# A change to a kernel

A Trainium2 kernel in raw Bass. Each change is traced through the code before it is run; then its result is given, and at the end why.

## The inputs

From the reference program:

~~~python
D_MODEL = 1024
BATCH = 1
SEQ = 256
DEPTH = 1
HEAD_DIM = 64
N_HEADS_A = D_MODEL // (2 * HEAD_DIM)
N_HEADS_B = D_MODEL // (2 * HEAD_DIM)
WIDTH_A = N_HEADS_A * HEAD_DIM
WIDTH_B = N_HEADS_B * HEAD_DIM
MIX_WIDTH = WIDTH_A + WIDTH_B
N_IDX_HEADS = 8
IDX_DIM = 64
TOPK_MAX = 256
D_FF = 2816
N_BUCKETS = 32
MAX_DISTANCE = 128
SPARSE_BLOCK = 32
SB_BLOCK = 128
N_SUBLAYERS = 3
N_MOD = 3 * N_SUBLAYERS
EPS = 1e-6
IN_SIZES = [WIDTH_A, WIDTH_A, WIDTH_A, N_IDX_HEADS * IDX_DIM, IDX_DIM, N_IDX_HEADS,
            WIDTH_B, WIDTH_B, WIDTH_B]
IN_COLS = sum(IN_SIZES)
IN_SPLITS = list(np.cumsum(IN_SIZES)[:-1])
FOURIER_GROUPS = 4
FOURIER_WIDTH = D_MODEL // 2
FOURIER_GROUP_DIM = FOURIER_WIDTH // FOURIER_GROUPS
MLA_HEADS = 8
QK_NOPE_DIM = 64
QK_ROPE_DIM = 32
V_HEAD_DIM = (D_MODEL // 2) // MLA_HEADS
Q_LORA_RANK = 384
KV_LORA_RANK = 256
Q_BLOCK = 128
ROPE_THETA = 10000.0
NORM_EPS = 1e-6
N_ADA = 9
SPLIT_1 = FOURIER_WIDTH
SPLIT_2 = SPLIT_1 + Q_LORA_RANK
def setup_inputs(seed=0):
    out = dict(first_inputs(seed))
    for name, value in second_inputs(seed + 1).items():
        if name != "x":
            out[name + "_2"] = value
    return out
def setup_inputs(seed=0):
    import zlib
    import numpy as np
    out = dict(_drawn_inputs(seed))
    spreads = {}
    factors = {'g_out_a': 5.218,
     'g_out_b': 5.179,
     'ada_b_2': 4.914,
     'ffn1_norm_2': 8.0,
     'mix_norm_2': 8.0,
     'q_norm_2': 8.0,
     'w_q_up_2': 8.0,
     'kv_norm_2': 8.0,
     'w_kv_up_2': 3.713,
     'w_mla_out_2': 3.765,
     'ffn2_norm_2': 55.033,
     'final_norm_2': 8.753}
    for name, (base, spread) in spreads.items():
        noise = np.random.default_rng([zlib.crc32(name.encode()), seed]).standard_normal(out[name].shape)
        drawn = base * np.exp(spread * noise) if base else spread * noise
        out[name] = __import__('jax').numpy.asarray(drawn.astype(out[name].dtype))
    for name, factor in factors.items():
        out[name] = (out[name] * factor).astype(out[name].dtype)
    return out
~~~

## The kernel

This version passes the check below. Parts that the changes do not touch are left out, as marked.

~~~python
from contextlib import ExitStack
import concourse.bass as bass
from concourse import mybir
F32 = mybir.dt.float32
F32R = mybir.dt.float32r
I32 = mybir.dt.int32
ALU = mybir.AluOpType
ACT = mybir.ActivationFunctionType
AX = mybir.AxisListType
P = 128
D = 1024
S = 256
T = S // P
KD = D // P
F = 2816
FC = 256
NC = F // FC
NB = 512
PIECE = 2048
# ... lines 20 to 23 left out
CAUSAL = 384
# ... lines 25 to 38 left out
def program(nc, a, out):
    ctx = ExitStack()
    with ctx:
        def sb(name, shape, dt=F32):
            return ctx.enter_context(nc.sbuf_tensor(name, shape, dt))
        def sem(name):
            return ctx.enter_context(nc.semaphore(name))
        x_res = sb("x_res", [P, T, D])
        y_row = sb("y_row", [P, T, D])
# ... lines 48 to 55 stand in the diff
        sil = sb("sil", [P, 2, S])
        h_act = sb("h_act", [P, 2, S])
        hT_hi = sb("hT_hi", [P, 2, S], F32R)
        hT_lo = sb("hT_lo", [P, 2, S], F32R)
        gate = sb("gate", [P, 2, D])
        arena_at = -(-nc.sbuf_base // 32) * 32
        arena = sb("arena", [P, ARENA])
        assert nc.sbuf_base == arena_at + 4 * ARENA
        e_hi = nc.alloc_sbuf_tensor_at("e_hi", [P, PIECE], F32R, offset=arena_at + 4 * 14336).ap()
# ... lines 65 to 70 left out
        ident = sb("ident", [P, P])
        ones = sb("ones", [P, P])
        tri = sb("tri", [P, P])
        vec_rows = sb("vec_rows", [P, 2, P])
        vec_col = sb("vec_col", [P, 2, P])
        mod_col = sb("mod_col", [P, 6, 2, KD])
        c_in = sb("c_in", [P, 2, KD])
        c_act = sb("c_act", [P, 2, KD])
        stat = sb("stat", [P, 64])
        minus_half = sb("minus_half", [P, 4])
        angle = sb("angle", [P, T, 16])
        trig = sb("trig", [P, 6, T, 16])
        pos_i = sb("pos_i", [P, T], I32)
        pos_f = sb("pos_f", [P, T])
        freq = sb("freq", [P, 16])
        gki = sb("gki", [P, DH])
        ps = ctx.enter_context(nc.psum_tensor("ps", [P, 8, NB], F32))
# ... lines 88 to 150 left out
        w_used = [sem(f"w_used{s}") for s in range(4)]
# ... lines 152 to 165 left out
        first_sum, shift_mm, last_row = map(sem, ["first_sum", "shift_mm", "last_row"])
        first_loaded = [sem(f"first_loaded{i}") for i in range(KD)]
# ... lines 168 to 181 left out
        n_tr = sem("n_tr")
        n_ready = sem("n_ready")
        n_act = sem("n_act")
        h_half = sem("h_half")
        n_hi = sem("n_hi")
        n_lo = sem("n_lo")
        h_done = sem("h_done")
        silu_done = sem("silu_done")
        h_ready = sem("h_ready")
# ... lines 191 to 196 stand in the diff
        grp_out = sem("grp_out")
        out_stored = sem("out_stored")
        sp_settled = sem("sp_settled")
        ki_ready, ki_tr, kiT_ready = map(sem, ["ki_ready", "ki_tr", "kiT_ready"])
        idx_mm, idx_relu, idx_acc = map(sem, ["idx_mm", "idx_relu", "idx_acc"])
        score_causal, sel_ready, mask_ready = map(sem, ["score_causal", "sel_ready", "mask_ready"])
        z_mm, z_out, z_ln, u_ready, u_masked = map(sem, ["z_mm", "z_out", "z_ln", "u_ready", "u_masked"])
        r_mm, r_out, loga_ready, a_exp, a_masked, ob_mm, ob_out = map(
            sem, ["r_mm", "r_out", "loga_ready", "a_exp", "a_masked", "ob_mm", "ob_out"])
        l_mm, l_out, lmax_ready, p_exp, p_tr, pT_out, oa_mm, oa_out = map(
# ... lines 207 to 210 left out
        dft_loaded, cu_mm, cu_out, f_mm, f_out, f_hi, f_lo = map(
            sem, ["dft_loaded", "cu_mm", "cu_out", "f_mm", "f_out", "f_hi", "f_lo"])
        trig_arg, trig_done, trig_ready = map(sem, ["trig_arg", "trig_done", "trig_ready"])
        lat_sq, lat_ready, lat_tr, lat_out, lat_hi, lat_lo = map(
            sem, ["lat_sq", "lat_ready", "lat_tr", "lat_out", "lat_hi", "lat_lo"])
        up_out, qk_ready, qk_tr, qkT_out = map(sem, ["up_out", "qk_ready", "qk_tr", "qkT_out"])
        qkT_odd = sem("qkT_odd")
        ya_out, yb_out = map(sem, ["ya_out", "yb_out"])
        s_mm, smax_ready, s_exp, s_tr, sT_out, om_mm, om_out = map(
            sem, ["s_mm", "smax_ready", "s_exp", "s_tr", "sT_out", "om_mm", "om_out"])
        omT_mm, omT_out, omT_hi, omT_lo = map(sem, ["omT_mm", "omT_out", "omT_hi", "omT_lo"])
        top_found, top_taken, o_ready, ob_ready = map(sem, ["top_found", "top_taken", "o_ready", "ob_ready"])
        SMALL = 16 * 13
        VECS = (104, 101)
        A0 = {"F0": 0, "M1": NC, "F1": NC + 6, "F2": 2 * NC + 6, "M2": 3 * NC + 6, "F3": 3 * NC + 14}
        B0 = {"F0": 0, "M1": NC, "F1": NC + 6, "F2": 2 * NC + 6, "M2": 3 * NC + 6, "F3": 3 * NC + 15}
        D0 = {"F0": 0, "M1": NC - 1, "F1": NC + 5, "F2": 2 * NC + 4, "M2": 3 * NC + 3, "F3": 3 * NC + 10}
        STAGES = ["F0", "M1", "F1", "F2", "M2", "F3"]
        FIRST_B = {"F0": SLOT_B, "F1": SLOT_B, "F2": SLOT_B, "F3": SLOT_D}
        FFN = ["F0", "F1", "F2", "F3"]
# ... lines 231 to 236 left out
        NORM = {"F0": 0, "M1": 1, "F1": 2, "F2": 3, "M2": 4, "F3": 5, "end": 6}
# ... lines 238 to 285 left out
        AFTER = {"F0": "M1", "M1": "F1", "F1": "F2", "F2": "M2", "M2": "F3", "F3": "end"}
        POST = {"F0": 0, "M1": 1, "F1": 2}
        RMS = [f"F0 {t}" for t in range(T)]
        for stage, after in AFTER.items():
            if stage == "M1":
                RMS += ["index keys", "M1 out b", "M1 out a"]
# ... lines 292 to 295 left out
        PAIRS = KD // 2
# ... lines 297 to 299 left out
        def act_norms(f):
            return sum(g not in ("F0", "O1", "O2") for g in NORMS[:NORMS.index(f)])
        def n_base(f):
            return 2 * (TRB[f] - len(ON_ACT) * act_norms(f))
        def cols_ready(e, f, t, pair):
            pairs = [(u, p) for u in range(T) for p in range(PAIRS)]
            if f != "F0" and (t, pair) in ON_ACT:
                e.wait_ge(n_act, 2 * (len(ON_ACT) * act_norms(f) + ON_ACT.index((t, pair)) + 1))
# ... lines 308 to 310 left out
            e.wait_ge(n_ready, n_base(f) + 2 * (pairs.index((t, pair)) + 1))
# ... lines 312 to 315 left out
        def hi(s, n=PIECE):
            return e_hi[:, 0:n] if s == SLOT_E else w_hi[:, s, 0:n]
        def lo(s, n=PIECE):
            return e_lo[:, 0:n] if s == SLOT_E else w_lo[:, s, 0:n]
# ... lines 320 to 323 left out
        def wait(e, s, v):
            if not (isinstance(v, int) and v <= 0):
                e.wait_ge(s, v)
        def gate_up(f, half, c):
            first = isinstance(c, int) and c == 0
            if half:
                if first:
                    return FIRST_B[f], B0[f] if FIRST_B[f] == SLOT_B else D0[f]
                return SLOT_B, c + (B0[f] if FIRST_B[f] == SLOT_B else B0[f] - 1)
# ... lines 333 to 338 stand in the diff
            return SLOT_D, c + (D0[f] if FIRST_B[f] == SLOT_B else D0[f] + 1)
        def piece2(name):
            i = ORDER2.index(name)
            s = SLOTS2[i]
            base = {SLOT_A: A0["M2"], SLOT_B: B0["M2"], SLOT_D: D0["M2"], SLOT_E: STAGES.index("M2")}[s]
            return s, base + SLOTS2[:i].count(s)
        SEQ1 = [(0, 0), (1, 0), "ki"] + [(half, g) for g in range(1, 7) for half in (1, 0)] + ["out 1 0", "out 1 1", "out 0 0", "out 0 1"]
        SLOTS1 = [SLOT_E, SLOT_B] + [(SLOT_A, SLOT_D, SLOT_B)[i % 3] for i in range(len(SEQ1) - 2)]
        def seq1(what):
            i = SEQ1.index(what)
            s = SLOTS1[i]
            base = {SLOT_A: A0["M1"], SLOT_B: B0["M1"], SLOT_D: D0["M1"], SLOT_E: STAGES.index("M1")}[s]
# ... lines 351 to 354 left out
        out1 = {(h, n): seq1(f"out {h} {n}") for h in range(2) for n in range(2)}
        kv_up = piece2("kv_up")
        def used(e, piece):
            e.wait_ge(w_used[piece[0]], piece[1] + 1)
        OUT0 = {"F0": 0, "M1": 3, "F1": 5, "F2": 8, "M2": 11, "F3": 13}
        last_out = {f: {1: down_piece(f, NC - 1)} for f in FFN}
        last_out["M1"] = {n: out1[0, n] for n in range(2)}
# ... lines 362 to 364 left out
        def x_junk(half):
            return sil[:].rearrange("p t n -> p (t n)") if half == 0 else gate[:, 0, 0:NB]
        prob4 = prob.rearrange("p a (b n) -> p (a b) n", n=NB)
        def rms_ready(e, name):
            e.wait_ge(rms_done, RMS.index(name) + 1)
        PT_DVE = [1, 2]
        def probs_ready(e, h):
            if h in PT_DVE:
                e.wait_ge(pT_dve, PT_DVE.index(h) + 1)
            else:
                e.wait_ge(pT_out, [g for g in range(H) if g not in PT_DVE].index(h) + 1)
        def output_ready(e, stage, t, n):
            if t == 0 or (stage[0] == "F" and n == 0):
                e.wait_ge(out_bank, OUT0[stage] + 2 * t + n + 1)
            else:
                used(e, last_out[stage][n])
        block = ctx.enter_context(nc.Block())
        @block.sync
        def _(sp):
            def raw_free(s, use):
                wait(sp, lo_ready[s], use)
# ... lines 386 to 406 left out
            def load_down(f, c):
# ... lines 408 to 411 left out
                for j in range(2):
                    sp.dma_start(dst[:, j], src[:, bass.ds(c * 2 + j, 1), :].rearrange("p a n -> p (a n)")
                                 if not isinstance(c, int) else src[:, c * 2 + j, :]).then_inc(raw_loaded[s], 16)
            def load_ada(f, half, j):
# ... lines 416 to 419 left out
                wait(sp, ada_done[half], j + n_ada[f])
                settle(j)
                sp.dma_start(ada_raw[:, half, 0:n], src[:, bass.ds(j, 1), c0:c0 + n].rearrange("p a n -> p (a n)")
                             if not isinstance(j, int) else src[:, j, c0:c0 + n]).then_inc(ada_loaded[half], 16)
            def ffn_loads(f, next_e, next_b):
# ... lines 425 to 430 left out
                wait(sp, h_done, 2 * NORM[f])
# ... lines 432 to 455 left out
            sp.dma_start(c_in[:, 0, :], a["c"].rearrange("a (p j) -> (a p) j", j=KD)).then_inc(c_loaded, 16)
            sp.dma_start(c_in[:, 1, :], a["c_2"].rearrange("a (p j) -> (a p) j", j=KD)).then_inc(c_loaded, 16)
# ... lines 458 to 481 left out
            sp.wait_ge(first_sum, SUMMED.index(5) + 1)
# ... lines 483 to 548 left out
        def _(pool):
# ... lines 550 to 556 left out
            def rms(name, dst, ss, s, v, more=None):
                pool.wait_ge(s, v)
                if more is None:
                    pool.tensor_scalar(ss, ss, EPS, None, ALU.add).then_inc(pool_step, 1)
                else:
                    pool.tensor_scalar(ss, ss, more, EPS, ALU.add, ALU.add).then_inc(pool_step, 1)
# ... lines 563 to 621 left out
        def _(act):
            copy = lambda o, i: act.activation(o, i, ACT.Copy)
            def split_hi(s, use, n=PIECE):
                act.wait_ge(raw_loaded[s], use * 32 + 32)
                wait(act, w_used[s], use)
                copy(hi(s, n), raw(s, n)).then_inc(hi_ready[s], 1)
            def norm_square(f, t):
# ... lines 629 to 632 left out
                for n in range(2):
                    act.wait_ge(h_done if n else h_half, 2 * NORM[f] - 1 + t)
                    cols = slice(n * NB, (n + 1) * NB)
                    act.activation(y_row[:, t, cols], x_res[:, t, cols], ACT.Square, scale=D ** -0.5,
                                   accum_out=stat[:, 2 * n + t:2 * n + t + 1]).then_inc(sq_done, 1)
            def norm_hi(f, t, pairs):
                for j in pairs:
                    cols = slice(t * P, (t + 1) * P)
                    if f != "F0" and (t, j) in ON_ACT:
                        act.wait_ge(n_tr, TRB[f] + PAIRS * t + j + 1)
                        for i in range(2):
                            k = 2 * j + i
                            act.activation(nT[:, k, cols], ps[:, norm_bank(f, t, j), i * P:(i + 1) * P], ACT.Identity,
                                           scale=mod_col[:, NORM[f], 0, k:k + 1], bias=mod_col[:, NORM[f], 1, k:k + 1]).then_inc(n_act, 1)
                    cols_ready(act, f, t, j)
                    copy(nT_hi[:, 2 * j:2 * j + 2, cols], nT[:, 2 * j:2 * j + 2, cols]).then_inc(n_hi, 1)
# ... lines 649 to 653 left out
            def boundary(stage, then=lambda: None):
# ... lines 655 to 658 left out
                if stage in POST:
                    output_squares(stage, 1)
                if f == "end":
                    norm_square(f, 1)
                    return
                norm_hi(f, 0, range(2))
                norm_square(f, 1)
                norm_hi(f, 0, range(2, PAIRS))
                then()
# ... lines 668 to 687 stand in the diff
                i = FFN.index(f)
                act.wait_ge(row_mm, STAGES.index(f) + 1)
                act.activation(sil[:, 0, :], ps[:, 0, 0:FC], ACT.Silu).then_inc(row_silu, 1)
                used(act, gate_up(f, 1, 0))
                act.activation(sil[:, 1, :], ps[:, 1, 0:FC], ACT.Silu).then_inc(silu_done, 1)
            def ffn(f, next_e=None, next_b=None, n=PIECE):
                row_silu_out(f)
                split_hi(*gate_up(f, 1, 1))
                body(f, 1)
                with act.Fori(2, NC - 1) as c:
                    body(f, c)
                body(f, NC - 1, extra=next_e and (*next_e, n))
                act.wait_ge(h_ready, NC * (FFN.index(f) + 1))
                copy(nT_hi[:, 0:2, :], h_act[:]).then_inc(ht_hi, 1)
                if next_b:
                    split_hi(*next_b, n)
            act.wait_ge(c_loaded, 32)
            act.activation(c_act[:], c_in[:], ACT.Silu).then_inc(c_ready, 1)
# ... lines 706 to 719 left out
            for h in range(H):
                act.wait_ge(toe_mm, h + 1)
                copy(toe_bc[:, h, :], ps[:, h % 4, 0:CAUSAL]).then_inc(toe_sb, 1)
# ... lines 723 to 725 left out
            split_hi(*gate_up("F0", 0, 0))
            norm_hi("F0", 0, range(1))
            split_hi(*gate_up("F0", 1, 0))
            norm_hi("F0", 0, range(1, PAIRS))
            split_hi(*gate_up("F0", 0, 1))
# ... lines 731 to 738 left out
            def row_group(g, i):
                used(act, piece1(0 if g else 1, g))
                for t in range(T):
                    copy(v_row[:, i, t, :], ps[:, 2 * (g % 2) + t, :]).then_inc(grp_out, 1)
            def out_square(half, i, t, s):
                act.wait_ge(s, t + 1)
                wait(act, osq_done, 2 * i + t - 1)
# ... lines 746 to 760 left out
            split_hi(*piece1(0, 3))
            transposed_group(2, TQB)
            split_hi(*piece1(1, 4))
            split_hi(*piece1(0, 4))
            transposed_group(3, TKB)
            split_hi(*piece1(1, 5))
            split_hi(*piece1(0, 5))
# ... lines 768 to 777 left out
            split_hi(*piece1(1, 6))
            split_hi(*piece1(0, 6))
            transposed_group(5, TQA)
            split_hi(*out1[1, 0])
            act.wait_ge(loga_ready, 1)
            act.activation(z_sb[:], z_sb[:], ACT.Exp).then_inc(a_exp, 1)
            for h in range(H):
                if h == 4:
                    split_hi(*out1[1, 1])
                for t in range(T):
                    act.wait_ge(lmax_ready, h + 1)
                    cols = slice(0, S) if t else slice(S, CAUSAL)
                    act.activation(u_sb[:, h, cols], u_sb[:, h, cols], ACT.Exp,
# ... lines 791 to 793 left out
            for h in range(H):
                if h == H - 1:
                    for j in range(2):
                        act.wait_ge(n_ready, n_base("O1") + 2 * j + 2)
                        copy(nT_hi[:, 4 + 2 * j:6 + 2 * j, :], ob_T[:, 2 * j:2 * j + 2, :]).then_inc(n_hi, 1)
                if h in PT_DVE:
                    out_square(1, 0, PT_DVE.index(h), ob_out)
                else:
                    act.wait_ge(p_tr, h + 1)
                    copy(e_sb[:, h, :], ps[:, 6 + h % 2, 0:CAUSAL]).then_inc(pT_out, 1)
# ... lines 804 to 813 stand in the diff
            ffn("F1", gate_up("F2", 0, 0), gate_up("F2", 1, 0))
            boundary("F1", lambda: split_hi(*gate_up("F2", 0, 1)))
            ffn("F2", piece2("q 0"), piece2("q 1"), 4 * QL)
            def hi2(name):
                split_hi(*piece2(name), {"q": 4 * QL, "kv": 4 * (KVL + ROPE), "q_up": 3 * QL}.get(name.split()[0], PIECE))
            boundary("F2", lambda: hi2("kv 0"))
            def group_done(name):
                s, use = piece2(name + " 1")
                act.wait_ge(w_used[s], use + 1)
            def row_out(name, bank, dst, n):
                group_done(name)
                for t in range(T):
                    copy(dst[:, t], ps[:, bank + t, 0:n]).then_inc(grp_out, 1)
# ... lines 827 to 836 left out
            for t in range(T):
                wait(act, lat_sq, 2 * t)
# ... lines 839 to 850 left out
            copy(hT_hi[:], h_act[:]).then_inc(lat_hi, 1)
            copy(xq_hi, nT[:, 0:3, :]).then_inc(lat_hi, 1)
            hi2("g1 0")
            for g in range(4):
                act.wait_ge(cu_mm, g + 1)
                copy(cu[:, g, :], ps[:, 4 + g, :]).then_inc(cu_out, 1)
            hi2("q_up 0")
            gate_group(0)
            used(act, kv_up)
            for t in range(T):
                for n in range(2):
                    copy(kv_row[:, t, n * NB:(n + 1) * NB], ps[:, 4 + 2 * t + n, :]).then_inc(up_out, 1)
# ... lines 863 to 869 left out
            copy(fr_hi, nT[:, 4:8, :]).then_inc(f_hi, 1)
# ... lines 871 to 890 left out
            copy(om_hi, omT).then_inc(omT_hi, 1)
            hi2("mla 1")
            hi2("out 0 0")
            def y_hi(j):
                act.wait_ge(n_ready, n_base("O2") + 2 * j + 2)
                copy(nT_hi[:, 2 * j:2 * j + 2, :], nT[:, 2 * j:2 * j + 2, :]).then_inc(n_hi, 1)
# ... lines 897 to 910 left out
        def _(dve):
# ... lines 912 to 916 left out
            def split_lo(s, use, n=PIECE):
                dve.wait_ge(hi_ready[s], use + 1)
                dve.tensor_tensor(lo(s, n), raw(s, n), hi(s, n).bitcast(F32), ALU.subtract).then_inc(lo_ready[s], 1)
# ... lines 920 to 922 left out
            def norm_cols(f, t, pair):
                cols = mod_col[:, NORM[f]]
                dve.wait_ge(n_tr, TRB[f] + PAIRS * t + pair + 1)
                for i in range(2):
                    k = 2 * pair + i
                    dve.tensor_scalar(nT[:, k, t * P:(t + 1) * P], ps[:, norm_bank(f, t, pair), i * P:(i + 1) * P],
                                      cols[:, 0, k:k + 1], cols[:, 1, k:k + 1], ALU.mult, ALU.add).then_inc(n_ready, 1)
            def norm_lo(f, t, pair):
                k, c = slice(2 * pair, 2 * pair + 2), slice(t * P, (t + 1) * P)
                dve.wait_ge(n_hi, TRB[f] + PAIRS * t + pair + 1)
                dve.tensor_tensor(nT_lo[:, k, c], nT[:, k, c], nT_hi[:, k, c].bitcast(F32), ALU.subtract).then_inc(n_lo, 1)
# ... lines 934 to 936 left out
            def fold_all(group):
                f = group.split()[0]
                for half in range(len(ada_steps[f])):
                    dve.wait_ge(ada_done[half], n_ada[f] + KD)
# ... lines 941 to 945 left out
            def mods_out(f):
                dve.wait_ge(fold_mm, FOLDS.index(f) + 1)
                for i, (_, blk, m, r) in enumerate(fold_cols.get(f, [])):
                    kind = 1 if m % 3 == 0 else 0
                    for a in range(P // Q):
                        rows = slice(a * Q, (a + 1) * Q)
                        last = dve.tensor_tensor(mod_col[rows, r, kind, :], ps[rows, fold_bank(f), i * Q + a:(i + 1) * Q:P // Q],
                                                 vec_col[rows, blk, KD * m:KD * m + KD], ALU.add)
                    link(last)
                    if not kind:
                        g = gain_at.get(r, (0, 72))
                        link(dve.scalar_tensor_tensor(mod_col[:, r, 0, :], mod_col[:, r, 0, :], 1.0,
                                                      vec_col[:, g[0], g[1]:g[1] + KD], ALU.add, ALU.mult))
            def gate_out(group, i):
# ... lines 960 to 962 left out
                dve.wait_ge(fold_mm, FOLDS.index(group) + 1)
                dve.wait_ge(gate_vecs, 16 * n_vecs[f])
                link(dve.tensor_tensor(v, ps[0:Q, gate_bank(group), i * Q:(i + 1) * Q], gate_in[:, 0, i, :], ALU.add))
# ... lines 966 to 973 left out
            def ada(f, half, j):
                if half >= len(ada_steps[f]):
                    return
                _, _, n, blk = ada_steps[f][half]
                dve.wait_ge(ada_loaded[half], j * 16 + 16 * (n_ada[f] + 1))
                acc = mod_acc[:, half, 0:n]
                if isinstance(j, int):
                    dve.tensor_scalar(acc, ada_raw[:, half, 0:n], c_act[:, blk, 0:1], None, ALU.mult).then_inc(ada_done[half], 1)
                else:
                    dve.wait_ge(ada_done[half], j + n_ada[f])
                    dve.scalar_tensor_tensor(acc, ada_raw[:, half, 0:n], c_act[:, blk, bass.ds(j, 1)], acc, ALU.mult, ALU.add)\
# ... lines 985 to 1007 stand in the diff
                i = FFN.index(f)
                wait(dve, ht_lo, NC * i)
                dve.wait_ge(row_silu, i + 1)
                dve.tensor_tensor(h_act[:, 0, :], ps[:, 0, FC:2 * FC], sil[:, 0, :], ALU.mult)
                dve.wait_ge(silu_done, NC * i + 1)
                dve.tensor_tensor(h_act[:, 1, :], ps[:, 1, FC:2 * FC], sil[:, 1, :], ALU.mult).then_inc(h_ready, 1)
            def ffn(f, next_e=None):
                split_lo(*gate_up(f, 0, 1))
                row_h(f)
                split_lo(*gate_up(f, 1, 1))
                if f == "F0":
                    dve.wait_ge(toe_stored, 16)
                body(f, 1, mods=True)
                with dve.Fori(2, KD + 1) as c:
                    body(f, c, mods=True)
                body(f, NC - 2, hook=lambda: fold_all(f))
                body(f, NC - 1, hook=lambda: outs(f), extra=next_e)
                dve.wait_ge(ht_hi, NC * (FFN.index(f) + 1))
                dve.tensor_tensor(nT_lo[:, 0:2, :], h_act[:], nT_hi[:, 0:2, :].bitcast(F32), ALU.subtract).then_inc(ht_lo, 1)
            def gated(stage, t, n):
# ... lines 1028 to 1033 left out
                cols = slice(n * NB, (n + 1) * NB)
                return dve.tensor_tensor(y_row[:, t, cols], ps[:, output_at(stage, t) + n, :], gate[:, gate_uses[stage][0], cols], ALU.mult)
            def updated(stage, t):
                if stage in POST:
                    rms_ready(dve, f"post {stage} {t}")
                for n in range(2):
                    v = slice(n * NB, (n + 1) * NB)
                    if stage in POST:
                        last = dve.scalar_tensor_tensor(x_res[:, t, v], y_row[:, t, v], stat[:, 10 + t:11 + t], x_res[:, t, v],
                                                        ALU.mult, ALU.add)
                    else:
                        last = dve.tensor_tensor(x_res[:, t, v], x_res[:, t, v], y_row[:, t, v], ALU.add)
                    last.then_inc(h_done if n else h_half, 1)
            def boundary(stage, next_b=None):
# ... lines 1048 to 1053 left out
                if f == "end":
# ... lines 1055 to 1087 left out
            def first_piece(i, acc):
                m, q = FIRST[i]
                for row in range(2):
# ... lines 1091 to 1098 left out
                    if row == 0:
                        dve.wait_ge(first_sum, SUMMED.index(i))
# ... lines 1101 to 1148 left out
            dve.tensor_reduce(stat[:, 12:14], ki2[:, :, 0:DH], AX.X, ALU.add).then_inc(ki_sq, 1)
# ... lines 1150 to 1161 left out
            for h in range(H):
                dve.wait_ge(idx_relu, h + 1)
                for t in (1, 0):
                    cols = slice(0, S) if t else slice(S, CAUSAL)
                    w = wi[:, t * H + h:t * H + h + 1]
                    if h == 0:
                        dve.tensor_scalar(score[:, cols], relu[:, 0, cols], w, None, ALU.mult).then_inc(idx_acc, 1)
                    else:
                        dve.wait_ge(idx_acc, 2 * h)
                        dve.scalar_tensor_tensor(score[:, cols], relu[:, h % 4, cols], w, score[:, cols],
                                                 ALU.mult, ALU.add).then_inc(idx_acc, 1)
            def topk(first, last):
                for r in range(first, last):
                    for t in (1, 0):
                        cols = slice(0, S) if t else slice(S, CAUSAL)
                        src = score if r == 0 else work
                        dve.max(stat[:, 48 + 8 * t:56 + 8 * t], src[:, cols]).then_inc(top_found, 1)
                    for t in (1, 0):
                        cols = slice(0, S) if t else slice(S, CAUSAL)
                        src = score if r == 0 else work
                        dve.wait_ge(top_found, 2 * r + 2 - t)
                        dve.match_replace(out=work[:, cols], in_to_replace=stat[:, 48 + 8 * t:56 + 8 * t],
                                          in_values=src[:, cols], imm_value=DONE).then_inc(top_taken, 1)
# ... lines 1185 to 1202 left out
            for half in range(2):
                heads = slice(HALF * half, HALF * half + HALF)
                dve.scalar_tensor_tensor(e_sb[:, heads], z_sb[:, heads], 0.0, e_sb[:, heads], ALU.max, ALU.add).then_inc(u_ready, 1)
# ... lines 1206 to 1212 left out
            for h in range(H):
# ... lines 1214 to 1217 left out
                for t in range(T):
                    cols = slice(0, S) if t else slice(S, CAUSAL)
# ... lines 1220 to 1303 left out
            dve.tensor_tensor(hT_lo[:], h_act[:], hT_hi[:].bitcast(F32), ALU.subtract).then_inc(lat_lo, 1)
# ... lines 1305 to 1339 left out
            dve.wait_ge(w_used[s], use + 1)
# ... lines 1341 to 1388 left out
            def gate_ya(n):
                s, use = piece2(f"fourier {n}")
                dve.wait_ge(w_used[s], use + 1)
# ... lines 1392 to 1394 left out
            def gate_yb(n):
                s, use = piece2(f"mla {n}")
                dve.wait_ge(w_used[s], use + 1)
# ... lines 1398 to 1401 left out
                dve.tensor_tensor(v, v, sig[:, :, n * NB:(n + 1) * NB], ALU.add).then_inc(yb_out, 1)
# ... lines 1403 to 1418 left out
            def y_lo(j):
                dve.wait_ge(n_hi, TRB["O2"] + j + 1)
                k = slice(2 * j, 2 * j + 2)
                dve.tensor_tensor(nT_lo[:, k, :], nT[:, k, :], nT_hi[:, k, :].bitcast(F32), ALU.subtract).then_inc(n_lo, 1)
# ... lines 1423 to 1445 left out
        def _(pe):
            def mm3(o, xh, xl, wh, wl, start, stop):
                pe.matmul(o, xh, wh, start=start, stop=False, skip_group_check=True)
                pe.matmul(o, xh, wl, start=False, stop=False, skip_group_check=True)
                return pe.matmul(o, xl, wh, start=False, stop=stop, skip_group_check=True)
# ... lines 1451 to 1462 left out
            def norm_waits(first_norm, tiles, kk):
                if first_norm is not None and kk % 2 == 0:
                    pe.wait_ge(n_lo, TRB[first_norm] + PAIRS * max(tiles) + kk // 2 + 1)
            def row_group(s, out_banks, n, first_norm=None, k_at=None, nk=4, x=None, start=None, stop=None, tiles=range(T), ks=None):
                for k in ks or range(nk):
                    kk = k_at + k
                    norm_waits(first_norm, tiles, kk)
                    for t in tiles:
                        xh, xl = x or (nT_hi, nT_lo)
                        last = mm3(out_banks[t], xh[:, kk, t * P:(t + 1) * P], xl[:, kk, t * P:(t + 1) * P],
                                   hi(s)[:, k * n:(k + 1) * n], lo(s)[:, k * n:(k + 1) * n],
                                   start=(k == 0 and bool(start)), stop=(k == nk - 1 and bool(stop)))
                return last
            def col_group(s, half, bank, first_norm=None, first_half=0):
                for k in range(4):
                    kk = 4 * half + k
                    norm_waits(first_norm, range(T), kk)
                    for i in range(4):
                        o = ps[:, bank + i // 2, (i % 2) * S:(i % 2 + 1) * S]
                        cols = slice(k * NB + i * P, k * NB + (i + 1) * P)
                        pe.matmul(o, hi(s)[:, cols], nT_hi[:, kk, :], start=(half == first_half and k == 0 and i % 2 == 0),
                                  stop=False, skip_group_check=True)
                        pe.matmul(o, hi(s)[:, cols], nT_lo[:, kk, :], start=False, stop=False, skip_group_check=True)
                        last = pe.matmul(o, lo(s)[:, cols], nT_hi[:, kk, :], start=False,
                                         stop=(half != first_half and k == 3), skip_group_check=True)
                return last
# ... lines 1489 to 1519 stand in the diff
                (s0, use0), (s1, use1) = down_piece(f, NC - 2), down_piece(f, NC - 1)
                for t in range(T):
                    weights(s0, use0)
                    pe.wait_ge(ht_lo, NC - 1 + i)
                    for j in range(2):
                        for n in range(2):
                            last = down_tile(s0, hT_hi, hT_lo, t, j, n, False, False)
                    if t:
                        last.then_inc(w_used[s0], 1)
                    weights(s1, use1)
                    pe.wait_ge(ht_lo, NC + i)
                    for n in range(2):
                        for j in range(2):
                            last = down_tile(s1, nT_hi, nT_lo, t, j, n, False, j == 1)
                        last.then_inc(w_used[s1] if t and n else out_bank, 1)
            def first_rows(f, pieces, n, banks):
                for t in range(T):
                    if f != "F0" and t == 0:
                        norm_transposes(f, t)
                    for half, (s, use) in enumerate(pieces):
                        weights(s, use)
                        o = [ps[:, b, 0:n] for b in banks]
                        if t:
                            row_group(s, o, n, f, 4 * half, start=(half == 0), stop=(half == 1), tiles=(t,)).then_inc(w_used[s], 1)
# ... lines 1544 to 1553 left out
            def row_transposes(f):
                pe.wait_ge(h_ready, NC * FFN.index(f) + 1)
                for j in range(2):
                    for t in range(T):
                        last = pe.transpose(ps[:, 0, j * S + t * P:j * S + (t + 1) * P], h_act[:, t, j * P:(j + 1) * P], ident[:])
                last.then_inc(row_tr, 1)
            def sum_folds(f):
                pe.wait_ge(folded, FOLDS.index(f) + 1)
                n = len(fold_cols.get(f, []))
                if n:
                    last = pe.matmul(ps[:, fold_bank(f), 0:n * Q], pick,
                                     folds[:, 0:n, :].rearrange("p n r -> p (n r)"), start=True, stop=True)
                for i in fold_gates.get(f, []):
                    last = pe.matmul(ps[0:Q, gate_bank(f), i * Q:(i + 1) * Q], gate_folds[:, i, :], pick[:, 0:Q], start=True, stop=True)
                last.then_inc(fold_mm, 1)
            def ffn(f):
                first_rows(f, [gate_up(f, half, 0) for half in range(2)], NB, (0, 1))
# ... lines 1571 to 1578 stand in the diff
            for h in range(H):
                if h >= 4:
                    pe.wait_ge(toe_sb, h - 3)
                pe.matmul(ps[:, h % 4, 0:CAUSAL], rel_bc[0:BUCKETS, h, :], onehot[0:BUCKETS, :], start=True, stop=True)\
                    .then_inc(toe_mm, 1)
            def shift_piece(i):
                m, q = FIRST[i]
                pe.wait_ge(first_loaded[i], 16)
                for row in range(2):
                    for k in range(KD):
                        at = row * D + k * P
                        last = pe.matmul(ps[:, 0, k:k + 1], first_at[i][:, at:at + P], c_act[:, 0, 2 * q + row:2 * q + row + 1],
                                         start=(i == ON_PE[0] and row == 0 and k == 0), stop=(i == ON_PE[1] and row == 1),
                                         skip_group_check=True)
# ... lines 1593 to 1602 left out
            sum_folds("shift")
# ... lines 1604 to 1606 left out
            sum_folds("scale")
            ffn("F0")
            def group_free(g):
                wait(pe, grp_out, 2 * (g - 1))
            def group_half(g, half, first_norm=None):
                s, use = piece1(half, g)
                weights(s, use)
                col_group(s, half, 2 * (g % 2), first_norm, 1 if g >= KI else 0).then_inc(w_used[s], 1)
            def value_half(g, half):
                s, use = piece1(half, g)
                weights(s, use)
                row_group(s, [ps[:, 2 * (g % 2) + t, :] for t in range(T)], NB, None, 4 * half,
                          start=(half == 1), stop=(half == 0)).then_inc(w_used[s], 1)
# ... lines 1620 to 1623 left out
            for k in range(KD):
# ... lines 1625 to 1628 left out
            last.then_inc(w_used[ki_piece[0]], 1)
# ... lines 1630 to 1641 left out
            for h in range(H):
# ... lines 1643 to 1647 left out
                pe.matmul(ps[:, 4 + h % 4, S:CAUSAL], q[:, 0:P], k[:, 0:P], start=True, stop=True,
                          skip_group_check=True).then_inc(idx_mm, 1)
# ... lines 1650 to 1656 left out
            for h in range(H):
# ... lines 1658 to 1663 left out
                pe.matmul(ps[:, 4 + h % 4, S:CAUSAL], k[:, P:S], q[:, P:S], start=True, stop=True,
                          skip_group_check=True).then_inc(z_mm, 1)
# ... lines 1666 to 1669 left out
            for h in range(H):
# ... lines 1671 to 1678 left out
                pe.matmul(b[:, P:S], ones[:], e_sb[:, h, S:CAUSAL], start=False, stop=True,
                          skip_group_check=True).then_inc(r_mm, 1)
            def logits(heads):
                for h in heads:
# ... lines 1683 to 1688 left out
                    pe.matmul(ps[:, 4 + h % 4, S:CAUSAL], q[:, 0:P], k[:, 0:P], start=True, stop=True,
                              skip_group_check=True).then_inc(l_mm, 1)
# ... lines 1691 to 1738 left out
            row_group(s0, banks[0], NB, None, 4, start=True).then_inc(w_used[s0], 1)
# ... lines 1740 to 1742 left out
            row_group(s1, banks[1], NB, None, 4, start=True).then_inc(w_used[s1], 1)
            pe.wait_ge(n_lo, TRB["O1"] + 4)
            for t in range(T):
                for n, (s, use) in enumerate((out1[0, 0], out1[0, 1])):
                    weights(s, use)
                    row_group(s, banks[n], NB, None, 0, stop=True, tiles=(t,)).then_inc(w_used[s] if t else out_bank, 1)
            ffn("F1")
            ffn("F2")
            def half2(name, n, banks, first_norm=None):
# ... lines 1752 to 1754 left out
                row_group(s, [ps[:, b, 0:n] for b in banks], n, first_norm, 4 * h, start=(h == 0), stop=(h == 1))\
                    .then_inc(w_used[s], 1)
# ... lines 1757 to 1783 left out
            for t in range(T):
                for n in range(2):
                    for k in range(2):
                        s = kv_up[0]
                        cols = slice(k * D + n * NB, k * D + (n + 1) * NB)
                        last = mm3(ps[:, 4 + 2 * t + n, :], hT_hi[:, k, t * P:(t + 1) * P], hT_lo[:, k, t * P:(t + 1) * P],
                                   hi(s)[:, cols], lo(s)[:, cols], start=(k == 0), stop=(k == 1))
            last.then_inc(w_used[kv_up[0]], 1)
# ... lines 1792 to 1794 left out
            for n in range(2):
                s, use = piece2(f"q_up {n}")
                weights(s, use)
                row_group(s, [ps[:, 4 + 2 * t + n, 0:QL] for t in range(T)], QL, None, 0, nk=3, x=(xq_hi, xq_lo),
                          start=True, stop=True).then_inc(w_used[s], 1)
# ... lines 1800 to 1833 left out
            def weighted(h):
                pe.wait_ge(sT_out, h + 1)
                for t in range(T):
                    for k in range(2):
                        last = pe.matmul(ps[:, 2 + t, h * DH:(h + 1) * DH], probT[:, h % 2, k * S + t * P:k * S + (t + 1) * P],
                                         kv_row[:, k, h * P + QK:(h + 1) * P], start=(k == 0), stop=(k == 1),
                                         skip_group_check=True)
                last.then_inc(om_mm, 1)
            def gate_rows(k):
# ... lines 1843 to 1845 left out
                if k == 3:
                    last.then_inc(w_used[s], 1)
# ... lines 1848 to 1867 left out
            def linear2(name, banks, x, ks=range(4)):
# ... lines 1869 to 1871 left out
                if 3 in ks:
                    last.then_inc(w_used[s], 1)
# ... lines 1874 to 1904 left out
            for n in range(2):
                s, use = piece2(f"out 0 {n}")
                weights(s, use)
                row_group(s, banks[n], NB, None, 0, start=True).then_inc(w_used[s], 1)
# ... lines 1909 to 1911 left out
            for t in range(T):
                for n in range(2):
                    s, use = piece2(f"out 1 {n}")
                    weights(s, use)
                    row_group(s, banks[n], NB, None, 4, stop=True, tiles=(t,)).then_inc(w_used[s] if t else out_bank, 1)
# ... lines 1917 to 1955 left out
~~~

## The check

Each version is built for the chip and then run in the instruction-level simulator with its race detector on. The run must end, and the outputs must be finite and agree with the reference within bounds. A version can fail by a data race, a semaphore race, a deadlock, NaN or inf, wrong values, a read of memory that it has not written, or a refusal by the build. The simulator fills memory that was never written with NaN and refuses most reads of bytes that still belong to an earlier tile.

## Change 1, to the kernel above

~~~diff
--- before.py
+++ after.py
@@ -48,8 +48,8 @@
         nT_at = -(-nc.sbuf_base // 32) * 32
         nT = sb("nT", [P, KD, S])
         assert nc.sbuf_base == nT_at + 4 * KD * S
-        nT_hi = sb("nT_hi", [P, KD, S], F32R)
-        nT_lo = sb("nT_lo", [P, KD, S], F32R)
+        nT_both = sb("nT_both", [P, KD, 2, S], F32R)
+        nT_hi, nT_lo = nT_both[:, :, 0, :], nT_both[:, :, 1, :]
         w_raw = sb("w_raw", [P, 3, PIECE])
         w_hi = sb("w_hi", [P, 3, PIECE], F32R)
         w_lo = sb("w_lo", [P, 3, PIECE], F32R)
@@ -191,6 +191,7 @@
         ht_hi = sem("ht_hi")
         ht_lo = sem("ht_lo")
         out_bank = sem("out_bank")
+        gate_mm, g_rest, g_sum, u_rest, u_sum = map(sem, ["gate_mm", "g_rest", "g_sum", "u_rest", "u_sum"])
         row_mm, row_silu, row_tr = map(sem, ["row_mm", "row_silu", "row_tr"])
         fsq_done = sem("fsq_done")
         dve_step = sem("dve_step")
@@ -333,6 +334,10 @@
             if first:
                 return SLOT_E, STAGES.index(f)
             return SLOT_A, c + (A0[f] - 1)
+        def wide(c):
+            return not isinstance(c, int) or 1 < c < NC - 1
+        def wide_at(f, c):
+            return c + ((NC - 3) * FFN.index(f) - 1)
         def down_piece(f, c):
             if isinstance(c, int) and c == NC - 1:
                 return SLOT_A, A0[f] + NC - 1
@@ -668,20 +673,31 @@
                 norm_hi(f, 1, range(PAIRS))
             def body(f, c, extra=None):
                 i = FFN.index(f) * NC
-                split_hi(*down_piece(f, c - 1))
                 if isinstance(c, int) and c == 1:
+                    split_hi(*down_piece(f, c - 1))
                     act.wait_ge(row_tr, FFN.index(f) + 1)
                     copy(hT_hi[:].rearrange("p j n -> p (j n)"), ps[:, 0, :]).then_inc(ht_hi, 1)
                 else:
                     act.wait_ge(h_ready, c + i)
                     copy(hT_hi[:], h_act[:]).then_inc(ht_hi, 1)
+                    split_hi(*down_piece(f, c - 1))
                 if extra:
                     split_hi(*extra)
                 split_hi(*(down_piece(f, c) if isinstance(c, int) and c == NC - 1 else gate_up(f, 0, c + 1)))
-                used(act, gate_up(f, 1, c))
-                wait(act, h_ready, c + i)
-                b = 2 if isinstance(c, int) and c == 1 else 0
-                act.activation(sil[:], ps[:, b, :].rearrange("p (k n) -> p k n", n=S), ACT.Silu).then_inc(silu_done, 1)
+                if wide(c):
+                    act.wait_ge(gate_mm, wide_at(f, c))
+                    act.wait_ge(h_ready, c + i)
+                    copy(sil[:], ps[:, 0:2, S:2 * S]).then_inc(g_rest, 1)
+                    act.wait_ge(g_sum, wide_at(f, c))
+                    act.activation(sil[:], sil[:], ACT.Silu).then_inc(silu_done, 1)
+                    used(act, gate_up(f, 1, c))
+                    act.wait_ge(ht_lo, c + i)
+                    copy(h_act[:], ps[:, 2:4, S:2 * S]).then_inc(u_rest, 1)
+                else:
+                    used(act, gate_up(f, 1, c))
+                    wait(act, h_ready, c + i)
+                    b = 2 if c == 1 else 0
+                    act.activation(sil[:], ps[:, b, :].rearrange("p (k n) -> p k n", n=S), ACT.Silu).then_inc(silu_done, 1)
                 if not (isinstance(c, int) and c == NC - 1):
                     split_hi(*gate_up(f, 1, c + 1))
             def row_silu_out(f):
@@ -804,10 +820,10 @@
             for t in range(T):
                 out_square(0, 1, t, oa_out)
             split_hi(*out1[0, 0])
-            split_hi(*out1[0, 1])
             for j in range(2):
                 act.wait_ge(n_ready, n_base("O1") + 2 * j + 6)
                 copy(nT_hi[:, 2 * j:2 * j + 2, :], nT[:, 2 * j:2 * j + 2, :]).then_inc(n_hi, 1)
+            split_hi(*out1[0, 1])
             split_hi(*gate_up("F1", 0, 0))
             split_hi(*gate_up("F1", 1, 0))
             boundary("M1", lambda: split_hi(*gate_up("F1", 0, 1)))
@@ -985,23 +1001,35 @@
                         .then_inc(ada_done[half], 1)
             def body(f, c, mods=False, hook=None, extra=None):
                 i = FFN.index(f) * NC
+                if mods and wide(c):
+                    ada(f, 0, c - 1)
                 split_lo(*down_piece(f, c - 1))
                 dve.wait_ge(ht_hi, c + i)
                 h = ps[:, 0, :].rearrange("p (j n) -> p j n", n=S) if isinstance(c, int) and c == 1 else h_act[:]
                 dve.tensor_tensor(hT_lo[:], h, hT_hi[:].bitcast(F32), ALU.subtract).then_inc(ht_lo, 1)
                 if mods:
-                    for half in range(2):
-                        ada(f, half, c - 1)
+                    if not wide(c):
+                        ada(f, 0, c - 1)
+                    ada(f, 1, c - 1)
                 if hook:
                     hook()
                 if extra:
                     split_lo(*extra)
                 split_lo(*(down_piece(f, c) if isinstance(c, int) and c == NC - 1 else gate_up(f, 0, c + 1)))
-                dve.wait_ge(silu_done, c + i + 1)
-                wait(dve, ht_lo, c + i)
-                b = 3 if isinstance(c, int) and c == 1 else 1
-                dve.tensor_tensor(h_act[:], ps[:, b, :].rearrange("p (k n) -> p k n", n=S), sil[:], ALU.mult)\
-                    .then_inc(h_ready, 1)
+                if wide(c):
+                    dve.wait_ge(g_rest, wide_at(f, c))
+                    dve.tensor_tensor(sil[:], ps[:, 0:2, 0:S], sil[:], ALU.add).then_inc(g_sum, 1)
+                    dve.wait_ge(u_rest, wide_at(f, c))
+                    dve.tensor_tensor(h_act[:], ps[:, 2:4, 0:S], h_act[:], ALU.add).then_inc(u_sum, 1)
+                    dve.wait_ge(silu_done, c + i + 1)
+                    dve.wait_ge(u_sum, wide_at(f, c))
+                    dve.tensor_tensor(h_act[:], h_act[:], sil[:], ALU.mult).then_inc(h_ready, 1)
+                else:
+                    dve.wait_ge(silu_done, c + i + 1)
+                    wait(dve, ht_lo, c + i)
+                    b = 3 if c == 1 else 1
+                    dve.tensor_tensor(h_act[:], ps[:, b, :].rearrange("p (k n) -> p k n", n=S), sil[:], ALU.mult)\
+                        .then_inc(h_ready, 1)
                 if not (isinstance(c, int) and c == NC - 1):
                     split_lo(*gate_up(f, 1, c + 1))
             def row_h(f):
@@ -1489,31 +1517,45 @@
             def gate_up_half(f, half, c):
                 s, use = gate_up(f, half, c)
                 weights(s, use)
-                col_group(s, half, 2 if isinstance(c, int) and c == 1 else 0).then_inc(w_used[s], 1)
+                if not wide(c):
+                    col_group(s, half, 2 if c == 1 else 0).then_inc(w_used[s], 1)
+                    return
+                for blocks in ((range(2), range(2, 4)) if half else (range(4),)):
+                    for k in range(4):
+                        kk = 4 * half + k
+                        for i in blocks:
+                            cols = slice(k * NB + i * P, k * NB + (i + 1) * P)
+                            pe.matmul(ps[:, i, :], hi(s)[:, cols], nT_both[:, kk].rearrange("p a n -> p (a n)"), start=(kk == 0),
+                                      stop=False, skip_group_check=True)
+                            last = pe.matmul(ps[:, i, 0:S], lo(s)[:, cols], nT_hi[:, kk, :], start=False, stop=(kk == KD - 1),
+                                             skip_group_check=True)
+                    if half and blocks[0] == 0:
+                        last.then_inc(gate_mm, 1)
+                last.then_inc(w_used[s], 1)
             def down_tile(s, xh, xl, t, j, n, start, stop):
                 return mm3(ps[:, 4 + 2 * t + n, :], xh[:, j, t * P:(t + 1) * P], xl[:, j, t * P:(t + 1) * P],
                            hi(s)[:, j * D + n * NB:j * D + (n + 1) * NB], lo(s)[:, j * D + n * NB:j * D + (n + 1) * NB],
                            start=start, stop=stop)
-            def body(f, c, mid=None, end=None):
+            def body(f, c, mid=None, first=None):
                 i = FFN.index(f) * NC
                 if not (isinstance(c, int) and c <= 1):
                     pe.wait_ge(h_ready, c + i)
+                if first:
+                    first()
                 gate_up_half(f, 0, c)
                 if mid:
                     mid()
                 gate_up_half(f, 1, c)
-                if end:
-                    end()
                 if isinstance(c, int) and c == NC - 1:
                     return
                 s, use = down_piece(f, c - 1)
                 weights(s, use)
                 pe.wait_ge(ht_lo, c + i)
-                first = isinstance(c, int) and c == 1
+                begin = isinstance(c, int) and c == 1
                 for t in range(T):
                     for j in range(2):
                         for n in range(2):
-                            last = down_tile(s, hT_hi, hT_lo, t, j, n, first and j == 0, False)
+                            last = down_tile(s, hT_hi, hT_lo, t, j, n, begin and j == 0, False)
                 last.then_inc(w_used[s], 1)
             def last_downs(f):
                 i = FFN.index(f) * NC
@@ -1571,8 +1613,8 @@
                 body(f, 1, mid=lambda: row_transposes(f))
                 with pe.Fori(2, NC - 2) as c:
                     body(f, c)
-                body(f, NC - 2, end=lambda: sum_folds(f))
-                body(f, NC - 1)
+                body(f, NC - 2)
+                body(f, NC - 1, first=lambda: sum_folds(f))
                 last_downs(f)
             pe.wait_ge(const_ready, 2)
             pe.wait_ge(rel_ready, 1)
~~~

### Trace

1. The diff, hunk by hunk.
 - nT_hi and nT_lo become interleaved views of `nT_both` [P, KD, 2, S]; the total bytes stay the same.
 - Five semaphores are added: gate_mm, g_rest, g_sum, u_rest, u_sum.
 - `wide(c)` and `wide_at` are added.
 - ACT body: for c ≠ 1, `split_hi(*down_piece(f, c - 1))` moves below the hT_hi copy. A wide branch reads banks 0 to 3, `sil` and `h_act`.
 - ACT in M1: the split of out1[0,1] moves below two nT_hi copies.
 - DVE body: ada half 0 moves to the front for wide trips, and sums are added.
 - PE: the wide matmuls write banks 0 to 3, and sum_folds moves from the end of body NC-2 to the start of body NC-1.

2. Counts. NC = 2816/256 = 11, so wide c is 2..9, eight trips, which equals NC-3. `wide_at` gives 1 for F0 c=2, 8 for c=9, and 9 for F1 c=2. Each new semaphore is incremented once per wide trip: `gate_mm` after blocks 0,1 of half 1, `g_rest` and `u_rest` on ACT, `g_sum` and `u_sum` on DVE. The waits match the first, middle (c=5, value 4) and last trips.

3. Wide matmuls. Is the new moving operand legal? `nT_both[:, kk].rearrange("p a n -> p (a n)")` is 512 contiguous elements, hi then lo. The output `ps[:, i, :]` is one 2 KiB bank. With start at kk = 0, each bank is cleared once and belongs to one block. Columns 0:S take w_hi·x_hi + w_lo·x_hi, and S:2S take w_hi·x_lo. Adding the two gives the old three-product sum, so the arithmetic holds.

4. PSUM bank access. When `gate_mm` rises, blocks 0 and 1 are complete and PE moves on to banks 2 and 3. ACT reads `ps[:, 0:2, S:2 * S]`, and DVE reads `ps[:, 0:2, 0:S]` only after g_rest. For banks 2 and 3, ACT waits on w_used of gate_up(f, 1, c), and DVE then waits on u_rest. Two engines never share a bank there. PE at the next trip waits `h_ready, c + i`, which DVE raises after all its sums, and those follow both ACT copies. Banks 0 to 3 are free by then.

5. At c=2 bank 0 held the row transposes. ACT copied it before ht_hi, DVE read it after ht_hi, and DVE's h_ready of body 1 follows. PE's wait for 2+i covers this.

6. `h_act` in the wide branch. ACT overwrites it after `act.wait_ge(ht_lo, c + i)`, and ACT's own hT_hi read ended earlier, since DVE needed ht_hi before ht_lo. DVE adds after u_rest and multiplies after its own u_sum wait. `sil` runs ACT copy, g_rest, DVE add, g_sum, ACT Silu. The copy itself waits h_ready c+i, which follows the previous multiply. Both are ordered.

7. Now the moved split in ACT. The new order for c ≥ 2 is `act.wait_ge(h_ready, c + i)`, then `copy(hT_hi[:], h_act[:]).then_inc(ht_hi, 1)`, then the split of down_piece(f, c-1). Who still reads hT_hi? PE body c-1 runs down_tile with hT_hi, after `pe.wait_ge(ht_lo, c - 1 + i)`, and ends with `last.then_inc(w_used[s], 1)`, where s is SLOT_D. What makes ACT see that increment before its copy?

8. In the old order the split came first. Inside it, `wait(act, w_used[s], use)` for down_piece(f, c-1) in SLOT_D requires every earlier use of that slot to be finished. The last of those is down_piece(f, c-2), which PE consumes in body c-1. That was the guard on hT_hi, and it now stands after the write.

9. Trip c=2, F0. PE body 1 does gate half 0, the row transposes, gate half 1 (w_used[SLOT_B]), and then eight down tiles of three matmuls each, reading hT_hi. ACT in body 1 waits only on gate_up(f, 1, 1), does Silu, then splits gate_up(f, 1, 2), whose wait is on SLOT_B. DVE multiplies after silu_done and raises h_ready to 2. ACT body 2 passes `h_ready >= 2` and writes hT_hi. No edge in this chain starts after PE's downs of body 1.

10. Trip c=3. h_ready 3 needs silu_done, u_sum and g_sum; these lead back to gate_mm and w_used[SLOT_B] of gate_up(f, 1, 2). PE issues both before `pe.wait_ge(ht_lo, 2 + i)` and the downs of body 2. The copy of body 3 is again unordered with PE's hT_hi reads. The same holds through c=10.

11. Could another wait supply the edge? The waits ACT makes in body c-1 are:
 - SLOT_D for down_piece(f, c-2), which proves only the downs of body c-2;
 - SLOT_A for gate_up(f, 0, c), which proves gate_up(f, 0, c-1);
 - SLOT_B, likewise for gate_up(f, 1, c);
 - ht_lo c-1, which PE's reads follow rather than precede.
 The SP load loop is left out. Its printed raw_free waits on lo_ready, and lo_ready for down_piece(f, c-1) comes only from DVE body c, after ACT's now later split. Nothing printed closes the gap.

12. hT_lo, for comparison: DVE writes it after `split_lo(*down_piece(f, c - 1))`, which waits hi_ready and through it ACT's w_used wait. hT_lo remains guarded; hT_hi does not. The Trainium skill calls the engines parallel and synchronized only through semaphores, so time alone does not order ACT against PE.

13. Remaining places. sum_folds now runs after h_ready of c=9, so banks 0 to 3 have been evacuated; fold_bank is left out. `outs(f)` on DVE waits for fold_mm in body NC-1, and PE supplies it at the start of that body without needing anything later from DVE. The M1 reordering depends on DVE lines left out: a DVE split_lo of out1[0,1] ahead of its n_ready increments would deadlock. The early ada wait depends on the unseen SP load order. Neither can be decided from the printed lines.

14. Weighing. The banks, sums and new counters close. The certain fault is the lost ordering between ACT's write of hT_hi in body c and PE's down reads in body c-1, met first at F0 c=2. Wrong values could follow if the copy really overtook the matmuls, but the race detector should report the missing order first. The forecast is a data race on hT_hi.

Verdict before the run: it fails with a data race (chance of passing: 9 in 100).

### Result

The version failed with a data race.

~~~text
RaceCondition: Single-core race (core 0)
WRITE(hT_hi) without proper synchronization with prior op READ(hT_hi) which is PE instruction #213, but this WRITE is only synchronized with PE instructions through #208.
Prior Instruction I-3498 :  PE Matmult out=[dt.float32@ps_set+2560:[[4096, 128], [1, 512]]] in=[dt.float32r@w_lo_set+4608:[[6144, 128], [1, 512]], dt.float32r@hT_hi_set:[[512, 128], [1, 128]]] start_tensor_calc=False stop_tensor_calc=False tile_size=(128, 128) tile_position=(0, 0) 
Current Instruction I-893 : ACT Activation wait:S[h_ready]>=R[Activation_Activation_ffn_fori_887_i_snap_890] out=[dt.float32r@hT_hi_set:[[512, 128], [1, 512]]] in=[dt.float32@h_act_set:[[512, 128], [1, 512]], 0, 1, 0] func=ActivationFunctionType.Copy  update:S[ht_hi]++1
~~~

## Trying a fix

Steps 7 to 9 found this: the message's WRITE is ACT's Fori copy I-893, waiting only on h_ready, and its READ is PE #213, a down matmul using hT_hi, beyond synchronized #208. The copy needs SLOT_D's preceding use, down_piece(f, c - 2); the moved split can stay.

~~~diff
--- before.py
+++ after.py
@@ -680,4 +680,5 @@
                 else:
                     act.wait_ge(h_ready, c + i)
+                    used(act, down_piece(f, c - 2))
                     copy(hT_hi[:], h_act[:]).then_inc(ht_hi, 1)
                     split_hi(*down_piece(f, c - 1))
~~~

At F0 c=2 the wait asks for w_used[SLOT_D] >= 1, which PE raises after body 1's last read of hT_hi; later trips and F3's extra SLOT_D use count likewise. PE's downs of body c-1 need only ht_lo and weights supplied before ACT's body c, so no cycle arises. The unseen SP order behind the early ada wait and DVE's M1 order remain the main risks of a second fault. Chance of passing: 83 in 100.

The patched version passed the check.

The patched version passes, so the added wait closes the reported pair and exposes no second fault. It was not run on a chip. This cures the fault: the wait counts the down tiles that read `hT_hi`. The wait asks for the same `w_used` count that the split used to ask for before the copy; the split itself stays behind the copy. "need only ht_lo and weights" leaves out the `h_ready` waits that PE passes earlier in body c-1; ACT's own `h_ready` wait in body c shows that their counts have been reached. The M1 move was not tested alone.

## Why change 1 failed

The deciding rule is from the Trainium skill's architecture page: engines run in parallel and only semaphores order them. Before the change, `wait(act, w_used[s], use)` inside `split_hi(*down_piece(f, c - 1))` protected `hT_hi` as well as the weight slot. A chip may overwrite the operand while PE still reads it (not run). Which trip the pair belongs to is not printed; likely the first loop trip against body 1.

The trace in hindsight. The forecast was right, with the real cause. Steps 7 to 9 decided it. Step 9 says too much with "waits only": ACT in body 1 also waits on `row_tr`, on `h_ready` and inside its splits, though no printed one of these waits proves the downs of body 1. Step 1 says that ACT's wide branch reads `h_act`; the branch writes it. The `sum_folds` call that step 1 puts at the end of body NC-2 stood before that body's down tiles. What step 6 calls ACT's own hT_hi read is ACT's read of `h_act` for the copy into `hT_hi`. Step 11's list of ACT's waits leaves out `h_ready`, `raw_loaded` inside the splits, `row_tr` in body 1 and, in a wide trip, `gate_mm` and `g_sum`; none of these proves the downs of body c-1. Step 13 left two doubts on omitted lines, the reordered M1 splits and the early `ada` call; it also rested on the unseen `outs(f)`. The patched version keeps all of these and passes, so the check finds no deadlock or race there. Step 11's unseen load loop supplied no edge, as the message confirms.

To carry over. When a wait, or a helper that contains one, is moved below an access on the same engine, list every buffer whose earlier accesses by other engines that wait also proved finished. Where the access that now comes first conflicts with one of them, look for another semaphore path from that earlier access to it.
